# A change to a kernel

A Trainium2 kernel in Tile. Each change is traced through the code before it is run; then its result is given, and at the end why.

## The inputs

From the reference program:

~~~python
D_MODEL = 1024
BATCH = 1
SEQ = 256
DEPTH = 1
HEAD_DIM = 64
NSA_HEADS = 4
NSA_W = NSA_HEADS * HEAD_DIM
NSA_CMP_LEN = 32
NSA_CMP_STRIDE = 16
NSA_CMP_HIDDEN = 256
NSA_SEL_BLOCK = 64
NSA_TOPN = 16
NSA_WINDOW = 512
MOBA_HEADS = 4
MOBA_W = MOBA_HEADS * HEAD_DIM
MOBA_BLOCK = 256
MOBA_TOPK = 3
CONV_CH = 256
CONV_WIDTH = 31
HGRN_HEADS = 4
HGRN_KDIM = 64
HGRN_VDIM = 64
HGRN_W = HGRN_HEADS * HGRN_VDIM
HGRN_CHUNK = 64
MIX_WIDTH = NSA_W + MOBA_W + CONV_CH + HGRN_W
IN_WIDTHS = (NSA_W, HEAD_DIM, HEAD_DIM, HEAD_DIM, HEAD_DIM, HEAD_DIM, HEAD_DIM, 3 * NSA_HEADS,
             MOBA_W, MOBA_W, MOBA_W, 2 * CONV_CH, HGRN_W, HGRN_W, HGRN_W, HGRN_W)
IN_COLS = NSA_W + 6 * HEAD_DIM + 3 * NSA_HEADS + 3 * MOBA_W + 2 * CONV_CH + 4 * HGRN_W
D_FF = 4 * D_MODEL
REL_BUCKETS = 32
REL_MAX_EXACT = 16
REL_MAX_DIST = 128
N_ATTN_HEADS = NSA_HEADS + MOBA_HEADS
Q_BLOCK = 128
LN_EPS = 1e-5
RMS_EPS = 1e-6
BIG = 1e9
DEEPNORM_ALPHA = (2 * DEPTH) ** 0.25
~~~

The reference program's inputs, by name, type and shape:

~~~text
x: float32 [1, 256, 1024]
w_in: float32 [1, 1024, 2956]
nsa_cmp_pe: float32 [1, 2, 32, 64]
nsa_cmp_w1: float32 [1, 2, 2048, 256]
nsa_cmp_b1: float32 [1, 2, 256]
nsa_cmp_w2: float32 [1, 2, 256, 64]
conv_dw_w: float32 [1, 31, 256]
conv_dw_b: float32 [1, 256]
conv_ln_g: float32 [1, 256]
conv_ln_b: float32 [1, 256]
conv_pw_w: float32 [1, 256, 256]
hgrn_lb_logits: float32 [1, 256]
hgrn_norm_g: float32 [1, 256]
w_out: float32 [1, 1024, 1024]
ln1_g: float32 [1, 1024]
ln1_b: float32 [1, 1024]
w_ff1: float32 [1, 1024, 4096]
w_ff2: float32 [1, 4096, 1024]
ln2_g: float32 [1, 1024]
ln2_b: float32 [1, 1024]
rel_bias: float32 [8, 32]
~~~

## The kernel

This version passes the check below.

~~~python
from contextlib import ExitStack
import numpy as np
import concourse.bass as bass
import concourse.tile as tile
from concourse import mybir
from concourse._compat import with_exitstack
F32 = mybir.dt.float32
F32R = mybir.dt.float32r
U32 = mybir.dt.uint32
AF = mybir.ActivationFunctionType
ALU = mybir.AluOpType
PSUM = bass.MemoryType.PSUM
DRAM = bass.MemoryType.DRAM
P = 128
S = 256
D = 1024
KT = D // P
D_FF = 4096
NC_CMP = 15
LEVELS = (32, 16, 8, 4, 2, 1)
ALPHA = 2.0 ** 0.25
LN_EPS = 1e-5
RMS_EPS = 1e-6
BIG = 3.0e38
C_ID, C_MEAN, C_BLK, C_HOT, C_LEV = 0, 128, 256, 384, 768
C_END = C_LEV + 64 * len(LEVELS)
R_DW, R_DB, R_CG, R_CB, R_HG, R_G1, R_B1, R_PE, R_BC = 0, 62, 64, 66, 68, 70, 78, 86, 118
R_END = 122
def shape_constants():
    c = np.zeros((P, C_END), np.float32)
    c[:, C_ID:C_ID + P] = np.eye(P)
    c[:, C_MEAN:C_MEAN + P] = 1.0 / 256.0
    for a in (0, 64):
        c[a:a + 64, C_BLK + a:C_BLK + a + 64] = 1.0 / 64.0
    d = np.arange(383) - 127
    n = np.maximum(d, 1)
    large = 16 + (np.log(n / 16.0) / np.log(8.0) * 16 + 1e-9).astype(np.int64)
    bucket = np.where(d < 16, np.maximum(d, 0), np.minimum(large, 31))
    bucket = np.where(d < 0, 32, bucket)
    c[bucket, C_HOT + np.arange(383)] = -1.0
    s = np.arange(P)[:, None]
    for i, b in enumerate(LEVELS):
        up = np.arange(P).reshape(-1, 2, b)[:, 1].reshape(1, -1)
        ok = (s // (2 * b) == up // (2 * b)) & (s % (2 * b) < b)
        c[:, C_LEV + 64 * i:C_LEV + 64 * (i + 1)] = ok
    return c
@with_exitstack
def layer(ctx, tc, I, const, out):
    nc = tc.nc
    V, A, T, G = nc.vector, nc.scalar, nc.tensor, nc.gpsimd
    cst = ctx.enter_context(tc.tile_pool(name="cst", bufs=1))
    raws = ctx.enter_context(tc.tile_pool(name="raws", bufs=5))
    his = ctx.enter_context(tc.tile_pool(name="his", bufs=3))
    los = ctx.enter_context(tc.tile_pool(name="los", bufs=3))
    wk = ctx.enter_context(tc.tile_pool(name="wk", bufs=1))
    dr = ctx.enter_context(tc.tile_pool(name="dr", bufs=1, space=DRAM))
    ps = ctx.enter_context(tc.tile_pool(name="ps", bufs=1, space=PSUM))
    def at_(rank):
        tc.cur_priority = int(rank * 10000)
    BUFS = dict(h=8, c=3, a=6)
    def t2_(tag, name, dt=F32):
        return wk.tile([P, 2, S], dt, name=name, tag=tag, bufs=BUFS[tag])
    def log_sigmoid(dst, z):
        A.activation(dst, z, AF.Abs)
        A.activation(dst, dst, AF.Exp, scale=-1.0)
        A.activation(dst, dst, AF.Ln, bias=1.0)
        V.scalar_tensor_tensor(dst, z, 0.0, dst, op0=ALU.min, op1=ALU.subtract)
    def bank(tag, shape, bufs):
        return ps.tile(shape, F32, name=tag, tag=tag, bufs=bufs)
    def mmbank():
        return bank("mm", [P, 2, S], 2)
    def tbank(shape):
        return bank("tt", shape, 2)
    def hbank(shape):
        return bank("hg", shape, 2)
    def abank(shape):
        return bank("acc", shape, 2)
    x = I["x"][0]
    def load_x(tiles, halves):
        for c in range(0, D, D // halves):
            for t in range(2):
                nc.sync.dma_start(tiles[t][:, c:c + D // halves], x[P * t:P * t + P, c:c + D // halves])
        return tiles
    cc = cst.tile([P, C_END], F32, name="cc")
    xn = load_x([wk.tile([P, D], F32, name="xn", tag="t4", bufs=3) for _ in range(2)], 2)
    nc.scalar.dma_start(cc[:, :C_MEAN], const[:, :C_MEAN])
    nc.gpsimd.dma_start(cc[:, C_MEAN:], const[:, C_MEAN:])
    A.preload_act_table_set("natural_log_exp_and_others")
    ident = cc[:, C_ID:C_ID + P]
    mean_m = cc[:, C_MEAN:C_MEAN + P]
    blk_m = cc[:, C_BLK:C_BLK + P]
    rows = cst.tile([P, P], F32, name="rows")
    for r0, n, name in ((R_DW, 62, "conv_dw_w"), (R_DB, 2, "conv_dw_b"), (R_CG, 2, "conv_ln_g"),
                        (R_CB, 2, "conv_ln_b"), (R_HG, 2, "hgrn_norm_g"), (R_G1, 8, "ln1_g"),
                        (R_B1, 8, "ln1_b"), (R_PE, 32, "nsa_cmp_pe"), (R_BC, 4, "nsa_cmp_b1")):
        ap = I[name]
        G.dma_start(rows[r0:r0 + n, :], bass.AP(tensor=ap.tensor, offset=ap.offset, ap=[[P, n], [1, P]]))
    relb = cst.tile([8, 32], F32, name="relb")
    G.dma_start(relb, I["rel_bias"])
    class Weight:
        def __init__(self, rank, shape, pieces, step):
            at_(rank)
            a, b = shape
            self.raw = raws.tile([P, 2048], F32, name="raw")[:, :a * b].rearrange("p (a b) -> p a b", a=a)
            for i, j, k, l, src in pieces:
                nc.sync.dma_start(self.raw[:, i:j, k:l], src)
            self.h = his.tile([P, 2048], F32R, name="hi")[:, :a * b].rearrange("p (a b) -> p a b", a=a)
            self.l = los.tile([P, 2048], F32R, name="lo")[:, :a * b].rearrange("p (a b) -> p a b", a=a)
            for i in range(0, a, step):
                j = min(a, i + step)
                A.activation(self.h[:, i:j], self.raw[:, i:j], AF.Copy)
                V.tensor_tensor(self.l[:, i:j], self.raw[:, i:j], self.h[:, i:j].bitcast(F32), op=ALU.subtract)
    def w_cols(rank, w, *ranges, step=4):
        w = w.rearrange("(k p) n -> p k n", p=P)
        pieces, o = [], 0
        for a, b in ranges:
            pieces += [(k, k + step, o, o + b - a, w[:, k:k + step, a:b]) for k in range(0, KT, step)]
            o += b - a
        return Weight(rank, (KT, o), pieces, step)
    def w_rows(rank, w, r0, n):
        w = w[r0:r0 + n * P, :].rearrange("(k p) n -> p k n", p=P)
        return Weight(rank, (n, w.shape[2]), [(0, n, 0, w.shape[2], w)], 1)
    chunk_no = iter(range(100))
    def in_cols(*ranges, step=4):
        c = next(chunk_no)
        w = w_cols(R_SPLIT + c, I["w_in"][0], *ranges, step=step)
        w.rank = R_PROJ + c
        return w
    R_SPLIT, R_EVAC, R_HGRN, R_CONV, R_CMP, R_NSA, R_MOBA, R_PROJ, R_TAPS, R_WO = (
        100, 150, 200, 210, 215, 220, 230, 300, 400, 500)
    R_NORM, R_ACT, R_FSPLIT, R_FF = 600, 640, 650, 700
    xh = wk.tile([P, KT, S], F32R, name="xh", tag="xh")
    xl = wk.tile([P, KT, S], F32R, name="xl", tag="xl")
    for k in range(0, KT, 2):
        pt = (tbank if k % 4 else hbank)([P, 2, S])
        for i in range(2):
            for t in range(2):
                T.transpose(pt[:, i, P * t:P * t + P], xn[t][:, P * (k + i):P * (k + i) + P], ident)
        A.activation(xh[:, k:k + 2], pt, AF.Copy)
        V.tensor_tensor(xl[:, k:k + 2], pt, xh[:, k:k + 2].bitcast(F32), op=ALU.subtract)
    def proj_t(w, tiles=2):
        at_(w.rank)
        dst = mmbank()
        for i in range(tiles):
            for k in range(KT):
                h, l = w.h[:, k, P * i:P * i + P], w.l[:, k, P * i:P * i + P]
                T.matmul(dst[:, i], h, xh[:, k], start=(k == 0), stop=False)
                T.matmul(dst[:, i], h, xl[:, k], start=False, stop=False)
                T.matmul(dst[:, i], l, xh[:, k], start=False, stop=(k == KT - 1))
        at_(R_EVAC)
        return dst
    def proj_n(w):
        at_(w.rank)
        n = w.h.shape[2]
        dst = mmbank()
        for t in range(2):
            for k in range(KT):
                h, l = xh[:, k, P * t:P * t + P], xl[:, k, P * t:P * t + P]
                T.matmul(dst[:, t, :n], h, w.h[:, k], start=(k == 0), stop=False)
                T.matmul(dst[:, t, :n], h, w.l[:, k], start=False, stop=False)
                T.matmul(dst[:, t, :n], l, w.h[:, k], start=False, stop=(k == KT - 1))
        at_(R_EVAC)
        return dst
    def evac(tag, name, src, scale=1.0):
        dst = t2_(tag, name)
        A.activation(dst, src, AF.Copy, scale=scale)
        return dst
    mixh = wk.tile([P, KT, S], F32R, name="mixh")
    mixl = wk.tile([P, KT, S], F32R, name="mixl")
    def mixed(k, src):
        pairs = [(mixh[:, 2 * k:2 * k + 2], mixl[:, 2 * k:2 * k + 2], src)] if not isinstance(src, list) else [
            (mixh[:, 2 * k + p], mixl[:, 2 * k + p], src[p]) for p in range(2)]
        for h, l, v in pairs:
            A.activation(h, v, AF.Copy)
            V.tensor_tensor(l, v, h.bitcast(F32), op=ALU.subtract)
    flat = lambda t: t.rearrange("p a s -> p (a s)")
    at_(R_HGRN)
    pr = hbank([P, R_END])
    T.transpose(pr, rows[:R_END, :], ident[:R_END, :R_END])
    cols = cst.tile([P, R_END], F32, name="cols")
    V.tensor_copy(cols, pr)
    eps_rms = cst.tile([P, 1], F32, name="eps_rms")
    G.memset(eps_rms, RMS_EPS)
    eps_ln = cst.tile([P, 1], F32, name="eps_ln")
    G.memset(eps_ln, LN_EPS)
    def half_tiles(r):
        return [(t, p, slice(64 * r, 64 * r + 64)) for t in range(2) for p in range(2)]
    cg_w = in_cols((1676, 1932), step=2)
    ca_w = in_cols((1420, 1676))
    at_(R_CONV)
    hc = wk.tile([P, 2, 30 + S], F32, name="hc")
    G.memset(hc[:, :, :30], 0.0)
    pcg = proj_t(cg_w)
    tg = t2_("c", "tg")
    log_sigmoid(tg, pcg)
    A.activation(tg, tg, AF.Exp)
    pca = proj_t(ca_w)
    V.tensor_tensor(hc[:, :, 30:], tg, pca, op=ALU.mult)
    at_(R_TAPS)
    yc = t2_("c", "yc")
    for k in range(31):
        for i in range(2):
            w = cols[:, R_DW + 2 * k + i:R_DW + 2 * k + i + 1]
            if k == 0:
                V.tensor_scalar(yc[:, i], hc[:, i, k:k + S], w, cols[:, R_DB + i:R_DB + i + 1],
                                op0=ALU.mult, op1=ALU.add)
            else:
                V.scalar_tensor_tensor(yc[:, i], hc[:, i, k:k + S], w, yc[:, i], op0=ALU.mult, op1=ALU.add)
    at_(R_HGRN + 2)
    relT = cst.tile([33, 8], F32, name="relT")
    pb = hbank([32, 8])
    T.transpose(pb, relb, ident[:8, :8])
    V.memset(relT[32:33, :], -BIG)
    V.tensor_copy(relT[:32, :], pb)
    pb2 = hbank([8, 384])
    T.matmul(pb2, relT, cc[:33, C_HOT:C_HOT + 384], start=True, stop=True)
    relv = cst.tile([8, 384], F32, name="relv")
    V.tensor_copy(relv, pb2)
    rel_d = dr.tile([8, 384], F32, name="rel_d")
    G.dma_start(rel_d, relv)
    toep = cst.tile([P, 8, S], F32, name="toep", tag="gb", bufs=1)
    G.dma_start(toep, bass.AP(tensor=rel_d.tensor, offset=rel_d.offset, ap=[[1, P], [384, 8], [1, S]]))
    def neg_bias(h0, nh, first, step, n):
        a = toep[:, h0, S - 1 - first:]
        dims = [list(a.ap[0])] + ([[2 * S, nh]] if nh > 1 else []) + [[-step, n]]
        return bass.AP(tensor=a.tensor, offset=a.offset, ap=dims)
    n1_w = in_cols((256, 448), (512, 576))
    n2_w = in_cols((448, 512), (576, 652))
    pk = proj_t(n1_w)
    kvc = wk.tile([P, S], F32, name="kvc")
    kk = [wk.tile([P, S], F32, name=f"kk{i}") for i in range(2)]
    ksw = [wk.tile([P, S], F32, name=f"ksw{i}") for i in range(2)]
    A.activation(kvc, pk[:, 0], AF.Copy)
    V.tensor_copy(ksw[0], pk[:, 1])
    for i in range(2):
        G.memset(kk[i][:, S - 1:], 0.0)
        G.dma_start(kk[i][:64, :], kvc[64 * i:64 * i + 64, :])
        G.dma_start(kk[i][64:, :S - 1], kvc[64 * i:64 * i + 64, 1:])
    G.dma_start(ksw[1][:64, :], ksw[0][64:, :])
    G.dma_start(ksw[1][64:, :], ksw[0][:64, :])
    qn_w = in_cols((0, 256))
    pn = proj_n(n2_w)
    vn = wk.tile([P, 2, 140], F32, name="vn")
    A.activation(vn, pn[:, :, :140], AF.Copy)
    at_(R_NSA)
    gate = wk.tile([P, 2, 4, 3], F32, name="gate")
    gflat = gate.rearrange("p t h f -> p t (h f)")
    log_sigmoid(gflat, vn[:, :, 128:140])
    A.activation(gate, gate, AF.Exp)
    def scores(qT, kT, hb):
        res = []
        for t in range(2):
            n = P * (t + 1)
            pr_ = wk.tile([P, 4, n], F32, name=f"p{t}", tag="t4" if t else "a", bufs=3 if t else BUFS["a"])
            mx = wk.tile([P, 4], F32, name=f"mx{t}", tag=f"mx{t}", bufs=2)
            sm = wk.tile([P, 4], F32, name=f"sm{t}", tag=f"sm{t}", bufs=2)
            for r in range(2):
                pp = tbank([P, 2, n])
                q = slice(64 * r, 64 * r + 64)
                for h in (r, r + 2):
                    T.matmul(pp[:, h // 2], qT[q, h // 2, P * t:P * t + P], kT(h)[q, :n], start=True, stop=True)
                for h in (r, r + 2):
                    V.tensor_tensor_reduce(out=pr_[:, h], in0=pp[:, h // 2], in1=neg_bias(hb + h, 1, S - n, 1, n),
                                           op0=ALU.add, op1=ALU.min, scale=1.0, scalar=BIG, accum_out=mx[:, h:h + 1])
            for h in range(4):
                A.activation(pr_[:, h], pr_[:, h], AF.Exp, scale=-1.0, bias=mx[:, h:h + 1], accum_out=sm[:, h:h + 1])
            res.append((pr_, sm))
        return res
    def weigh(res, g):
        for t in range(2):
            pr_, sm = res[t]
            V.reciprocal(sm, sm)
            if g is not None:
                V.tensor_tensor(sm, sm, gate[:, t, :, g], op=ALU.mult)
            for h in range(4):
                A.activation(pr_[:, h], pr_[:, h], AF.Copy, scale=sm[:, h:h + 1])
    def p_trans(res):
        p0 = wk.tile([P, 4, S], F32, name="pt0", tag="t4", bufs=3)
        p1 = wk.tile([P, 4, P], F32, name="pt1", tag="a", bufs=BUFS["a"])
        for dst, t, s in ((p0[:, :, :P], 0, 0), (p0[:, :, P:], 1, 0), (p1, 1, 1)):
            pt_ = tbank([P, 4, P])
            for h in range(4):
                T.transpose(pt_[:, h], res[t][0][:, h, P * s:P * s + P], ident)
            A.activation(dst, pt_, AF.Copy)
        return p0, p1
    def pv(po, pts, vv, first, last):
        p0, p1 = pts
        for p in range(2):
            for r in range(2):
                h = 2 * p + r
                o = po[p][64 * r:64 * r + 64]
                T.matmul(o, vv(0, h), p0[:, h], start=first, stop=False)
                T.matmul(o[:, P:], vv(1, h), p1[:, h], start=False, stop=last)
    qn = evac("a", "qn", proj_t(qn_w), -0.125)
    f_w = in_cols((2188, 2444))
    q_w = in_cols((1932, 2188))
    pz = proj_t(f_w)
    at_(R_HGRN)
    logf = t2_("h", "logf")
    log_sigmoid(logf, pz)
    kf = t2_("h", "kf")
    V.tensor_tensor(kf, logf, pz, op=ALU.subtract)
    A.activation(kf, kf, AF.Exp)
    scan_m = cst.tile([P, 2 * S], F32, name="scan_m")
    G.memset(scan_m, 1.0)
    G.memset(scan_m.rearrange("p (a b) -> p a b", b=64)[:, :, 0:1], 0.0)
    cum = t2_("h", "cum")
    V.tensor_tensor_scan(flat(cum), scan_m, flat(logf), 0.0, op0=ALU.mult, op1=ALU.add)
    i_w = in_cols((2444, 2700))
    qf = evac("h", "qf", proj_t(q_w))
    g_w = in_cols((2700, 2956))
    iv = evac("h", "iv", proj_n(i_w))
    at_(R_CMP)
    blk = [wk.tile([P, 16, 32], F32, name=f"blk{i}", tag="c", bufs=BUFS["c"]) for i in range(2)]
    for i in range(2):
        G.memset(blk[i], 0.0)
        src = bass.AP(tensor=kk[i].tensor, offset=kk[i].offset, ap=[list(kk[i].ap[0]), [2, 16], [16, NC_CMP]])
        pe = cols[:, R_PE + 16 * i:R_PE + 16 * i + 16]
        V.tensor_tensor(blk[i][:, :, :NC_CMP], src, pe[:, :, None].to_broadcast([P, 16, NC_CMP]), op=ALU.add)
    w1 = I["nsa_cmp_w1"][0]
    ph = abank([P, S])
    for c in range(2):
        chunk = []
        for i in range(2):
            raw = raws.tile([P, 2048], F32, name="raw").rearrange("p (a b) -> p a b", a=8)
            nc.sync.dma_start(raw, w1[i, 1024 * c:1024 * c + 1024, :].rearrange("(k p) n -> p k n", p=P))
            chunk.append(raw)
        for j in range(8):
            for i in range(2):
                a = 64 * i + 32 * (j % 2)
                T.matmul(ph[a:a + 32, :], blk[i][:, 8 * c + j, :], chunk[i][:, j, :],
                         start=(c == 0 and j < 2), stop=(c == 1 and j >= 6))
    w2 = cst.tile([P, 2, 2, 64], F32, name="w2")
    G.dma_start(w2, I["nsa_cmp_w2"][0].rearrange("i (k p) n -> p i k n", p=P))
    w2k = cst.tile([P, 2, 2, 64], F32, name="w2k")
    for r in range(2):
        G.tensor_copy(w2k[:, :, r, :], w2[:, 0])
    hid = wk.tile([P, S], F32, name="hid", tag="s1", bufs=2)
    A.activation(hid, ph, AF.Copy)
    pht = abank([P, 2, 2, 32])
    selr = cst.tile([P, 2, 32], F32, name="selr")
    for i in range(2):
        V.tensor_tensor(selr[:, i], ident[:, 64 * i:64 * i + 32], ident[:, 64 * i + 32:64 * i + 64], op=ALU.add)
    for c in range(2):
        T.matmul(pht[:, c], hid[:, P * c:P * c + P], selr, start=True, stop=True)
    u = wk.tile([P, 2, 2, 32], F32, name="u")
    b1 = cols[:, R_BC:R_BC + 4].rearrange("p (i c) -> p c i", i=2)
    V.tensor_tensor(u, pht, b1[:, :, :, None].to_broadcast([P, 2, 2, 32]), op=ALU.add)
    u2 = wk.tile([P, 2, 2, 32], F32, name="u2")
    u3 = wk.tile([P, 2, 2, 32], F32, name="u3")
    c0 = 2.0 * float(np.sqrt(2.0 / np.pi))
    V.tensor_tensor(u2, u, u, op=ALU.mult)
    V.tensor_scalar(u2, u2, 0.044715 * c0, c0, op0=ALU.mult, op1=ALU.add)
    V.tensor_tensor(u2, u2, u, op=ALU.mult)
    log_sigmoid(u3, u2)
    A.activation(u3, u3, AF.Exp)
    V.tensor_tensor(u3, u3, u, op=ALU.mult)
    hv4 = wk.tile([P, 2, 4, 32], F32, name="hv4")
    V.tensor_copy(hv4, u3[:, :, 1][:, :, None].to_broadcast([P, 2, 4, 32]))
    pkc = abank([P, 2, 64])
    for c in range(2):
        T.matmul(pkc[:, 0, :32], w2k[:, c].rearrange("p r n -> p (r n)"), u3[:, c, 0, :], start=(c == 0), stop=(c == 1))
    for c in range(2):
        T.matmul(pkc[:, 1], hv4[:, c].rearrange("p r n -> p (r n)"), w2[:, 1, c], start=(c == 0), stop=(c == 1))
    kcT = wk.tile([P, 32], F32, name="kcT")
    V.tensor_copy(kcT, pkc[:, 0, :32])
    vc4 = wk.tile([P, 64], F32, name="vc4")
    V.tensor_copy(vc4, pkc[:, 1])
    at = wk.tile([P, 2, 4, P], F32, name="at")
    a01 = t2_("h", "a01").rearrange("p a (b s) -> p (a b) s", b=2)
    def lev_split(t, b):
        v = flat(t).rearrange("p (n u b) -> p n u b", u=2, b=b)
        return v[:, :, 0], v[:, :, 1]
    def hgrn_exp(b):
        dd = t2_("h", "dd")
        lo, up = lev_split(cum, b)
        dlo, dup = lev_split(dd, b)
        ref = lo[:, :, b - 1:b].to_broadcast(list(lo.shape))
        V.tensor_tensor(dlo, ref, lo, op=ALU.subtract)
        if b == 64:
            V.tensor_copy(dup, up)
        else:
            V.tensor_tensor(dup, up, ref, op=ALU.subtract)
        return dd
    def hgrn_qk(dd, b):
        A.activation(dd, dd, AF.Exp)
        qk = t2_("h", "qk")
        for o, e, a in zip(lev_split(qk, b), lev_split(dd, b), (lev_split(kf, b)[0], lev_split(qf, b)[1])):
            V.tensor_tensor(o, e, a, op=ALU.mult)
        return qk
    for r in range(2):
        pd = hbank([P, 4, P])
        for i, (t, p, q) in enumerate(half_tiles(r)):
            T.matmul(pd[:, i], qf[q, p, P * t:P * t + P], kf[q, p, P * t:P * t + P], start=True, stop=True)
        V.tensor_tensor(at[:, r], pd, ident[:, None, :].to_broadcast([P, 4, P]), op=ALU.mult)
    for li, b in enumerate(LEVELS):
        qk = hgrn_qk(hgrn_exp(b), b)
        up = lev_split(qk, b)[1].rearrange("p (a n) b -> p a n b", a=2)
        nb = 64 // b
        msk = cc[:, C_LEV + 64 * li:C_LEV + 64 * (li + 1)].bitcast(U32).rearrange("p (n b) -> p n b", b=b)
        for r in range(2):
            pl = hbank([P, 4, 64])
            for i, (t, p, q) in enumerate(half_tiles(r)):
                T.matmul(pl[:, i], qk[q, p, P * t:P * t + P], up[q, p, nb * t:nb * t + nb], start=True, stop=True)
            dst = at[:, r].rearrange("p a (n u b) -> p a n u b", u=2, b=b)[:, :, :, 1]
            V.copy_predicated(dst, msk[:, None].to_broadcast([P, 4, nb, b]), pl.rearrange("p a (n b) -> p a n b", b=b))
    dd = hgrn_exp(64)
    last = lambda c: cum[:, :, 64 * c + 63:64 * c + 64].to_broadcast([P, 2, 64])
    cblk = lambda t, c: t[:, :, 64 * c:64 * c + 64]
    de = t2_("h", "de")
    V.tensor_tensor(cblk(de, 0), cblk(dd, 0), last(1), op=ALU.add)
    V.tensor_tensor(cblk(de, 1), last(1), cblk(cum, 1), op=ALU.subtract)
    V.tensor_copy(cblk(de, 2), cblk(cum, 2))
    V.tensor_tensor(cblk(de, 3), cblk(cum, 3), last(2), op=ALU.add)
    qk = hgrn_qk(dd, 64)
    for r in range(2):
        pl = hbank([64, 4, 64])
        for i, (t, p, q) in enumerate(half_tiles(r)):
            T.matmul(pl[:, i], qk[q, p, P * t:P * t + 64], qk[q, p, P * t + 64:P * t + P], start=True, stop=True)
        A.activation(at[:64, r, :, 64:], pl, AF.Copy)
    A.activation(de, de, AF.Exp)
    qk = t2_("h", "qk")
    V.tensor_tensor(qk[:, :, :P], de[:, :, :P], kf[:, :, :P], op=ALU.mult)
    V.tensor_tensor(qk[:, :, P:], de[:, :, P:], qf[:, :, P:], op=ALU.mult)
    for r in range(2):
        pl = hbank([P, 2, P])
        q = slice(64 * r, 64 * r + 64)
        for p in range(2):
            T.matmul(pl[:, p], qk[q, p, :P], qk[q, p, P:], start=True, stop=True)
        A.activation(a01[:, r::2], pl, AF.Copy)
    pg = proj_t(g_w)
    gg = t2_("h", "gg")
    log_sigmoid(gg, pg)
    at_(R_HGRN + 1)
    po = [abank([P, S]) for _ in range(2)]
    for p in range(2):
        for r in range(2):
            h = 2 * p + r
            o = po[p][64 * r:64 * r + 64]
            vv = [iv[:, t, 64 * h:64 * h + 64] for t in range(2)]
            T.matmul(o[:, :P], vv[0], at[:, r, p], start=True, stop=True)
            T.matmul(o[:, P:], vv[0], a01[:, h], start=True, stop=False)
            T.matmul(o[:, P:], vv[1], at[:, r, 2 + p], start=False, stop=True)
    osq = t2_("h", "osq")
    for p in range(2):
        A.activation(osq[:, p], po[p], AF.Square)
    pm = hbank([P, 2, S])
    T.matmul(pm, blk_m, osq, start=True, stop=True)
    rs = t2_("h", "rs")
    A.activation(rs, pm, AF.Ln, bias=eps_rms)
    V.scalar_tensor_tensor(rs, rs, -0.5, gg, op0=ALU.mult, op1=ALU.add)
    A.activation(rs, rs, AF.Exp)
    for p in range(2):
        V.scalar_tensor_tensor(rs[:, p], po[p], cols[:, R_HG + p:R_HG + p + 1], rs[:, p], op0=ALU.mult, op1=ALU.mult)
    mixed(3, rs)
    at_(R_NSA + 1)
    pon = [abank([P, S]) for _ in range(2)]
    res = scores(qn, lambda h: ksw[h % 2], 0)
    weigh(res, 1)
    pv(pon, p_trans(res), lambda s, h: vn[:, s, 0:64], True, False)
    res = scores(qn, lambda h: ksw[1 - h % 2], 0)
    weigh(res, 2)
    pv(pon, p_trans(res), lambda s, h: vn[:, s, 64:128], False, False)
    pc = wk.tile([P, 2, 4, 32], F32, name="pc")
    G.memset(pc, 0.0)
    cm = wk.tile([P, 8], F32, name="cm")
    cs = wk.tile([P, 8], F32, name="cs")
    pcs = [tbank([P, 4, 32]) for _ in range(2)]
    for r in range(2):
        for i, (t, p, q) in enumerate(half_tiles(r)):
            T.matmul(pcs[r][:, i], qn[q, p, P * t:P * t + P], kcT[q, :], start=True, stop=True)
    for t in range(2):
        n = 15 if t else 7
        pct_, cmt, cst_ = pc[:, t, :, :n], cm[:, 4 * t:4 * t + 4], cs[:, 4 * t:4 * t + 4]
        for r in range(2):
            V.tensor_tensor(pc[:, t, r::2, :n], pcs[r][:, 2 * t:2 * t + 2, :n],
                            neg_bias(r, 2, 31 if t else 159, 16, n), op=ALU.add)
        V.tensor_reduce(out=cmt, in_=pct_, op=ALU.min, axis=mybir.AxisListType.X)
        V.tensor_scalar(cmt, cmt, 1.0e38, None, op0=ALU.min)
        V.tensor_tensor(pct_, cmt[:, :, None].to_broadcast([P, 4, n]), pct_, op=ALU.subtract)
        A.activation(pct_, pct_, AF.Exp)
        V.tensor_reduce(out=cst_, in_=pct_, op=ALU.add, axis=mybir.AxisListType.X)
        V.tensor_scalar(cst_, cst_, 1e-30, None, op0=ALU.max)
        V.reciprocal(cst_, cst_)
        V.tensor_tensor(cst_, cst_, gate[:, t, :, 0], op=ALU.mult)
        V.tensor_tensor(pct_, pct_, cst_[:, :, None].to_broadcast([P, 4, n]), op=ALU.mult)
    pct = tbank([P, 2, P])
    for t in range(2):
        T.transpose(pct[:, t], pc[:, t].rearrange("p h n -> p (h n)"), ident)
    pcT = wk.tile([P, 2, P], F32, name="pcT", tag="s1", bufs=2)
    V.tensor_copy(pcT, pct)
    for p in range(2):
        for r in range(2):
            h = 2 * p + r
            T.matmul(pon[p][64 * r:64 * r + 64], vc4[32 * h:32 * h + 32, :],
                     pcT[32 * h:32 * h + 32].rearrange("p t s -> p (t s)"), start=False, stop=True)
    mixed(0, pon)
    at_(R_CONV + 1)
    pw = cst.tile([P, 2, S], F32, name="pw")
    G.dma_start(pw, I["conv_pw_w"][0].rearrange("(k p) n -> p k n", p=P))
    pmn = hbank([P, S])
    for i in range(2):
        T.matmul(pmn, mean_m, yc[:, i], start=(i == 0), stop=(i == 1))
    V.tensor_tensor(yc, yc, pmn[:, None, :].to_broadcast([P, 2, S]), op=ALU.subtract)
    ysq = t2_("c", "ysq")
    A.activation(ysq, yc, AF.Square)
    pvr = hbank([P, S])
    for i in range(2):
        T.matmul(pvr, mean_m, ysq[:, i], start=(i == 0), stop=(i == 1))
    rc = wk.tile([P, S], F32, name="rc", tag="s1", bufs=2)
    A.activation(rc, pvr, AF.Ln, bias=eps_ln)
    A.activation(rc, rc, AF.Exp, scale=-0.5)
    V.tensor_tensor(yc, yc, rc[:, None, :].to_broadcast([P, 2, S]), op=ALU.mult)
    for i in range(2):
        V.tensor_scalar(yc[:, i], yc[:, i], cols[:, R_CG + i:R_CG + i + 1], cols[:, R_CB + i:R_CB + i + 1],
                        op0=ALU.mult, op1=ALU.add)
    log_sigmoid(ysq, yc)
    A.activation(ysq, ysq, AF.Exp)
    V.tensor_tensor(yc, yc, ysq, op=ALU.mult)
    pco = hbank([P, 2, S])
    for o in range(2):
        for i in range(2):
            T.matmul(pco[:, o], pw[:, i, P * o:P * o + P], yc[:, i], start=(i == 0), stop=(i == 1))
    mixed(2, pco)
    qm_w = in_cols((652, 908))
    km_w = in_cols((908, 1164))
    qm = evac("a", "qm", proj_t(qm_w), -0.125)
    vm_w = in_cols((1164, 1420))
    km = evac("a", "km", proj_t(km_w))
    at_(R_MOBA)
    res = scores(qm, lambda h: km[:, h // 2], 4)
    weigh(res, None)
    pts = p_trans(res)
    vm = evac("a", "vm", proj_n(vm_w))
    at_(R_MOBA + 1)
    pom = [abank([P, S]) for _ in range(2)]
    pv(pom, pts, lambda s, h: vm[:, s, 64 * h:64 * h + 64], True, True)
    mixed(1, pom)
    order = (2, 3, 0, 1)
    wo = {k: w_rows(R_SPLIT + next(chunk_no), I["w_out"][0], 256 * k, 2) for k in order}
    def gain_bias(n):
        gb = cst.tile([P, 2, D], F32, name="gb", tag="gb", bufs=1)
        for i, c in enumerate("gb"):
            ap = I[f"ln{n}_{c}"]
            G.dma_start(gb[:, i], bass.AP(tensor=ap.tensor, offset=ap.offset, ap=[[0, P], [1, D]]))
        return gb
    at_(R_WO)
    gb1 = gain_bias(1)
    pwo = [[flat(mmbank()) for c in range(2)], [hbank([P, 512]) for c in range(2)]]
    for ki, k in enumerate(order):
        for t in range(2):
            for c in range(2):
                sl = slice(512 * c, 512 * c + 512)
                for j in range(2):
                    h, l = mixh[:, 2 * k + j, P * t:P * t + P], mixl[:, 2 * k + j, P * t:P * t + P]
                    T.matmul(pwo[t][c], h, wo[k].h[:, j, sl], start=(ki == 0 and j == 0), stop=False)
                    T.matmul(pwo[t][c], h, wo[k].l[:, j, sl], start=False, stop=False)
                    T.matmul(pwo[t][c], l, wo[k].h[:, j, sl], start=False, stop=(ki == 3 and j == 1))
    at_(R_SPLIT + next(chunk_no))
    x1 = raws.tile([P, 2, D], F32, name="raw")
    x1 = load_x([x1[:, t] for t in range(2)], 1)
    def norm(dst, res, banks):
        st = wk.tile([P, 2, 6], F32, name="st", tag="st", bufs=2)
        for c in range(2):
            V.scalar_tensor_tensor(dst[:, 512 * c:512 * c + 512], res[:, 512 * c:512 * c + 512], ALPHA, banks[c],
                                   op0=ALU.mult, op1=ALU.add)
            V.bn_stats(st[:, c], dst[:, 512 * c:512 * c + 512])
        mv = wk.tile([P, 2], F32, name="mv", tag="mv", bufs=2)
        V.bn_aggr(mv, st)
        y = wk.tile([P, 3], F32, name="nw", tag="nw", bufs=2)
        ve = y[:, 2:3]
        V.tensor_scalar(ve, mv[:, 1:2], LN_EPS, None, op0=ALU.add)
        A.activation(y[:, 0:1], ve, AF.Ln)
        A.activation(y[:, 0:1], y[:, 0:1], AF.Exp, scale=-0.5)
        V.scalar_tensor_tensor(y[:, 1:2], y[:, 0:1], y[:, 0:1], ve, op0=ALU.mult, op1=ALU.mult)
        V.tensor_scalar(y[:, 1:2], y[:, 1:2], -0.5, 1.5, op0=ALU.mult, op1=ALU.add)
        V.tensor_tensor(y[:, 0:1], y[:, 0:1], y[:, 1:2], op=ALU.mult)
        return mv[:, 0:1], y[:, 0:1]
    x1h = wk.tile([P, KT, S], F32R, name="x1h", tag="xh")
    x1l = wk.tile([P, KT, S], F32R, name="x1l", tag="xl")
    for t in range(2):
        at_(R_NORM + t)
        r = x1[t]
        mu, rstd = norm(r, r, pwo[t])
        for k0 in range(0, KT, 4):
            V.tensor_scalar(r[:, P * k0:P * k0 + 512], r[:, P * k0:P * k0 + 512], mu, rstd, op0=ALU.subtract, op1=ALU.mult)
            pt = abank([P, 4, P])
            f = wk.tile([P, 4, P], F32, name="f1", tag="h", bufs=BUFS["h"])
            for k in range(4):
                T.transpose(pt[:, k], r[:, P * (k0 + k):P * (k0 + k) + P], ident)
            hs = x1h[:, k0:k0 + 4, P * t:P * t + P]
            for k in range(4):
                gc, bc = cols[:, R_G1 + k0 + k:R_G1 + k0 + k + 1], cols[:, R_B1 + k0 + k:R_B1 + k0 + k + 1]
                A.activation(hs[:, k], pt[:, k], AF.Identity, scale=gc, bias=bc)
                V.tensor_scalar(f[:, k], pt[:, k], gc, bc, op0=ALU.mult, op1=ALU.add)
            V.tensor_tensor(x1l[:, k0:k0 + 4, P * t:P * t + P], f, hs.bitcast(F32), op=ALU.subtract)
        at_(R_FF + 50)
        V.tensor_tensor(r, r, gb1[:, 0], op=ALU.mult)
        V.tensor_tensor(r, r, gb1[:, 1], op=ALU.add)
    NG = D_FF // 256
    po2 = [[b([P, 512]) for c in range(2)] for b in (tbank, hbank)]
    def ff1(g):
        w = w_cols(R_FSPLIT + g, I["w_ff1"][0], (256 * g, 256 * g + 256))
        w2_ = w_rows(R_FSPLIT + g + 0.5, I["w_ff2"][0], 256 * g, 2)
        at_(R_FF + 2 * g)
        pf = mmbank()
        for i in range(2):
            for k in range(KT):
                h, l = w.h[:, k, P * i:P * i + P], w.l[:, k, P * i:P * i + P]
                T.matmul(pf[:, i], h, x1h[:, k], start=(k == 0), stop=False)
                T.matmul(pf[:, i], h, x1l[:, k], start=False, stop=False)
                T.matmul(pf[:, i], l, x1h[:, k], start=False, stop=(k == KT - 1))
        at_(R_ACT)
        sq = t2_("h", "fs")
        A.activation(sq, pf, AF.Relu)
        V.tensor_tensor(sq, sq, sq, op=ALU.mult)
        hh = t2_("h", "fh", F32R)
        A.activation(hh, sq, AF.Copy)
        ll = t2_("h", "fl", F32R)
        V.tensor_tensor(ll, sq, hh.bitcast(F32), op=ALU.subtract)
        return w2_, hh, ll
    def ff2(g, w, hh, ll):
        at_(R_FF + 2 * g + 3)
        for t in range(2):
            for i in range(2):
                h, l = hh[:, i, P * t:P * t + P], ll[:, i, P * t:P * t + P]
                for c in range(2):
                    sl = slice(512 * c, 512 * c + 512)
                    T.matmul(po2[t][c], h, w.h[:, i, sl], start=(g == 0 and i == 0), stop=False)
                    T.matmul(po2[t][c], h, w.l[:, i, sl], start=False, stop=False)
                    T.matmul(po2[t][c], l, w.h[:, i, sl], start=False, stop=(g == NG - 1 and i == 1))
    prev = ff1(0)
    for g in range(1, NG):
        cur = ff1(g)
        ff2(g - 1, *prev)
        prev = cur
    ff2(NG - 1, *prev)
    at_(R_FF + 60)
    gb2 = gain_bias(2)
    for t in range(2):
        at_(R_NORM + 10 + t)
        r = x1[t]
        mu, rstd = norm(r, r, po2[t])
        for c in range(2):
            sl = slice(512 * c, 512 * c + 512)
            V.scalar_tensor_tensor(r[:, sl], r[:, sl], mu, gb2[:, 0, sl], op0=ALU.subtract, op1=ALU.mult)
            V.scalar_tensor_tensor(r[:, sl], r[:, sl], rstd, gb2[:, 1, sl], op0=ALU.mult, op1=ALU.add)
            nc.sync.dma_start(out[0, P * t:P * t + P, sl], r[:, sl])
_INS = ["x", "w_in", "nsa_cmp_pe", "nsa_cmp_w1", "nsa_cmp_b1", "nsa_cmp_w2", "conv_dw_w", "conv_dw_b",
        "conv_ln_g", "conv_ln_b", "conv_pw_w", "hgrn_norm_g", "w_out", "ln1_g", "ln1_b", "w_ff1", "w_ff2",
        "ln2_g", "ln2_b", "rel_bias"]
def kernel(**inputs):
    import concourse.bacc as bacc
    from concourse.bass_utils import run_bass_kernel_spmd
    nc = bacc.Bacc("TRN2", target_bir_lowering=False, num_devices=1)
    arrays, aps = {}, {}
    for name in _INS:
        a = np.ascontiguousarray(inputs[name])
        arrays[f"in_{name}_dram"] = a
        aps[name] = nc.dram_tensor(f"in_{name}_dram", a.shape, mybir.dt.from_np(a.dtype), kind="ExternalInput").ap()
    c = shape_constants()
    arrays["in_const_dram"] = c
    const = nc.dram_tensor("in_const_dram", c.shape, F32, kind="ExternalInput").ap()
    out = nc.dram_tensor("out_0_dram", (1, S, D), F32, kind="ExternalOutput").ap()
    with tile.TileContext(nc, schedule_with_timeline_sim=True) as tc:
        layer(tc, aps, const, out)
    r = run_bass_kernel_spmd(nc, [arrays], core_ids=[0])
    return r.results[0]["out_0_dram"]
~~~

## The check

Each version is built for the chip and then run in the instruction-level simulator with its race detector on. The run must end, and the outputs must be finite and agree with the reference within bounds. A version can fail by a data race, a semaphore race, a deadlock, NaN or inf, wrong values, a read of memory that it has not written, or a refusal by the build. The simulator fills memory that was never written with NaN and refuses most reads of bytes that still belong to an earlier tile. Tile gives a tile its slot at its first write; tiles of one tag take their slots in the order in which the code first writes them, while other ready work may be reordered; a deadlock over slots is found when the kernel is built.

## Change 1, to the kernel above

~~~diff
--- before.py
+++ after.py
@@ -84,7 +84,9 @@
     cc = cst.tile([P, C_END], F32, name="cc")
     xn = load_x([wk.tile([P, D], F32, name="xn", tag="t4", bufs=3) for _ in range(2)], 2)
     nc.scalar.dma_start(cc[:, :C_MEAN], const[:, :C_MEAN])
-    nc.gpsimd.dma_start(cc[:, C_MEAN:], const[:, C_MEAN:])
+    relb = cst.tile([8, 32], F32, name="relb")
+    nc.scalar.dma_start(relb, I["rel_bias"])
+    nc.scalar.dma_start(cc[:33, C_HOT:C_LEV], const[:33, C_HOT:C_LEV])
     A.preload_act_table_set("natural_log_exp_and_others")
     ident = cc[:, C_ID:C_ID + P]
     mean_m = cc[:, C_MEAN:C_MEAN + P]
@@ -95,8 +97,8 @@
                         (R_B1, 8, "ln1_b"), (R_PE, 32, "nsa_cmp_pe"), (R_BC, 4, "nsa_cmp_b1")):
         ap = I[name]
         G.dma_start(rows[r0:r0 + n, :], bass.AP(tensor=ap.tensor, offset=ap.offset, ap=[[P, n], [1, P]]))
-    relb = cst.tile([8, 32], F32, name="relb")
-    G.dma_start(relb, I["rel_bias"])
+    G.dma_start(cc[:, C_MEAN:C_HOT], const[:, C_MEAN:C_HOT])
+    G.dma_start(cc[:, C_LEV:], const[:, C_LEV:])
     class Weight:
         def __init__(self, rank, shape, pieces, step):
             at_(rank)
@@ -174,38 +176,6 @@
             A.activation(h, v, AF.Copy)
             V.tensor_tensor(l, v, h.bitcast(F32), op=ALU.subtract)
     flat = lambda t: t.rearrange("p a s -> p (a s)")
-    at_(R_HGRN)
-    pr = hbank([P, R_END])
-    T.transpose(pr, rows[:R_END, :], ident[:R_END, :R_END])
-    cols = cst.tile([P, R_END], F32, name="cols")
-    V.tensor_copy(cols, pr)
-    eps_rms = cst.tile([P, 1], F32, name="eps_rms")
-    G.memset(eps_rms, RMS_EPS)
-    eps_ln = cst.tile([P, 1], F32, name="eps_ln")
-    G.memset(eps_ln, LN_EPS)
-    def half_tiles(r):
-        return [(t, p, slice(64 * r, 64 * r + 64)) for t in range(2) for p in range(2)]
-    cg_w = in_cols((1676, 1932), step=2)
-    ca_w = in_cols((1420, 1676))
-    at_(R_CONV)
-    hc = wk.tile([P, 2, 30 + S], F32, name="hc")
-    G.memset(hc[:, :, :30], 0.0)
-    pcg = proj_t(cg_w)
-    tg = t2_("c", "tg")
-    log_sigmoid(tg, pcg)
-    A.activation(tg, tg, AF.Exp)
-    pca = proj_t(ca_w)
-    V.tensor_tensor(hc[:, :, 30:], tg, pca, op=ALU.mult)
-    at_(R_TAPS)
-    yc = t2_("c", "yc")
-    for k in range(31):
-        for i in range(2):
-            w = cols[:, R_DW + 2 * k + i:R_DW + 2 * k + i + 1]
-            if k == 0:
-                V.tensor_scalar(yc[:, i], hc[:, i, k:k + S], w, cols[:, R_DB + i:R_DB + i + 1],
-                                op0=ALU.mult, op1=ALU.add)
-            else:
-                V.scalar_tensor_tensor(yc[:, i], hc[:, i, k:k + S], w, yc[:, i], op0=ALU.mult, op1=ALU.add)
     at_(R_HGRN + 2)
     relT = cst.tile([33, 8], F32, name="relT")
     pb = hbank([32, 8])
@@ -224,29 +194,6 @@
         a = toep[:, h0, S - 1 - first:]
         dims = [list(a.ap[0])] + ([[2 * S, nh]] if nh > 1 else []) + [[-step, n]]
         return bass.AP(tensor=a.tensor, offset=a.offset, ap=dims)
-    n1_w = in_cols((256, 448), (512, 576))
-    n2_w = in_cols((448, 512), (576, 652))
-    pk = proj_t(n1_w)
-    kvc = wk.tile([P, S], F32, name="kvc")
-    kk = [wk.tile([P, S], F32, name=f"kk{i}") for i in range(2)]
-    ksw = [wk.tile([P, S], F32, name=f"ksw{i}") for i in range(2)]
-    A.activation(kvc, pk[:, 0], AF.Copy)
-    V.tensor_copy(ksw[0], pk[:, 1])
-    for i in range(2):
-        G.memset(kk[i][:, S - 1:], 0.0)
-        G.dma_start(kk[i][:64, :], kvc[64 * i:64 * i + 64, :])
-        G.dma_start(kk[i][64:, :S - 1], kvc[64 * i:64 * i + 64, 1:])
-    G.dma_start(ksw[1][:64, :], ksw[0][64:, :])
-    G.dma_start(ksw[1][64:, :], ksw[0][:64, :])
-    qn_w = in_cols((0, 256))
-    pn = proj_n(n2_w)
-    vn = wk.tile([P, 2, 140], F32, name="vn")
-    A.activation(vn, pn[:, :, :140], AF.Copy)
-    at_(R_NSA)
-    gate = wk.tile([P, 2, 4, 3], F32, name="gate")
-    gflat = gate.rearrange("p t h f -> p t (h f)")
-    log_sigmoid(gflat, vn[:, :, 128:140])
-    A.activation(gate, gate, AF.Exp)
     def scores(qT, kT, hb):
         res = []
         for t in range(2):
@@ -291,7 +238,84 @@
                 o = po[p][64 * r:64 * r + 64]
                 T.matmul(o, vv(0, h), p0[:, h], start=first, stop=False)
                 T.matmul(o[:, P:], vv(1, h), p1[:, h], start=False, stop=last)
+    def half_tiles(r):
+        return [(t, p, slice(64 * r, 64 * r + 64)) for t in range(2) for p in range(2)]
+    qm_w = in_cols((652, 908), step=2)
+    km_w = in_cols((908, 1164))
+    qm = evac("a", "qm", proj_t(qm_w), -0.125)
+    vm_w = in_cols((1164, 1420))
+    km = evac("a", "km", proj_t(km_w))
+    at_(R_MOBA)
+    res = scores(qm, lambda h: km[:, h // 2], 4)
+    weigh(res, None)
+    pts = p_trans(res)
+    vm = evac("a", "vm", proj_n(vm_w))
+    at_(R_MOBA + 1)
+    pom = [abank([P, S]) for _ in range(2)]
+    pv(pom, pts, lambda s, h: vm[:, s, 64 * h:64 * h + 64], True, True)
+    mixed(1, pom)
+    at_(R_HGRN)
+    pr = hbank([P, R_END])
+    T.transpose(pr, rows[:R_END, :], ident[:R_END, :R_END])
+    cols = cst.tile([P, R_END], F32, name="cols")
+    V.tensor_copy(cols, pr)
+    eps_rms = cst.tile([P, 1], F32, name="eps_rms")
+    G.memset(eps_rms, RMS_EPS)
+    eps_ln = cst.tile([P, 1], F32, name="eps_ln")
+    G.memset(eps_ln, LN_EPS)
+    cg_w = in_cols((1676, 1932))
+    ca_w = in_cols((1420, 1676))
+    at_(R_CONV)
+    hc = wk.tile([P, 2, 30 + S], F32, name="hc")
+    G.memset(hc[:, :, :30], 0.0)
+    pcg = proj_t(cg_w)
+    tg = t2_("c", "tg")
+    log_sigmoid(tg, pcg)
+    A.activation(tg, tg, AF.Exp)
+    pca = proj_t(ca_w)
+    V.tensor_tensor(hc[:, :, 30:], tg, pca, op=ALU.mult)
+    at_(R_TAPS)
+    yc = t2_("c", "yc")
+    for k in range(31):
+        for i in range(2):
+            w = cols[:, R_DW + 2 * k + i:R_DW + 2 * k + i + 1]
+            if k == 0:
+                V.tensor_scalar(yc[:, i], hc[:, i, k:k + S], w, cols[:, R_DB + i:R_DB + i + 1],
+                                op0=ALU.mult, op1=ALU.add)
+            else:
+                V.scalar_tensor_tensor(yc[:, i], hc[:, i, k:k + S], w, yc[:, i], op0=ALU.mult, op1=ALU.add)
+    n1_w = in_cols((256, 448), (512, 576))
+    n2_w = in_cols((448, 512), (576, 652))
+    pk = proj_t(n1_w)
+    kvc = wk.tile([P, S], F32, name="kvc")
+    kk = [wk.tile([P, S], F32, name=f"kk{i}") for i in range(2)]
+    ksw = [wk.tile([P, S], F32, name=f"ksw{i}") for i in range(2)]
+    A.activation(kvc, pk[:, 0], AF.Copy)
+    V.tensor_copy(ksw[0], pk[:, 1])
+    for i in range(2):
+        G.memset(kk[i][:, S - 1:], 0.0)
+        G.dma_start(kk[i][:64, :], kvc[64 * i:64 * i + 64, :])
+        G.dma_start(kk[i][64:, :S - 1], kvc[64 * i:64 * i + 64, 1:])
+    G.dma_start(ksw[1][:64, :], ksw[0][64:, :])
+    G.dma_start(ksw[1][64:, :], ksw[0][:64, :])
+    qn_w = in_cols((0, 256))
+    pn = proj_n(n2_w)
+    vn = wk.tile([P, 2, 140], F32, name="vn")
+    A.activation(vn, pn[:, :, :140], AF.Copy)
+    at_(R_NSA)
+    gate = wk.tile([P, 2, 4, 3], F32, name="gate")
+    gflat = gate.rearrange("p t h f -> p t (h f)")
+    log_sigmoid(gflat, vn[:, :, 128:140])
+    A.activation(gate, gate, AF.Exp)
     qn = evac("a", "qn", proj_t(qn_w), -0.125)
+    at_(R_NSA + 1)
+    pon = [abank([P, S]) for _ in range(2)]
+    res = scores(qn, lambda h: ksw[h % 2], 0)
+    weigh(res, 1)
+    pv(pon, p_trans(res), lambda s, h: vn[:, s, 0:64], True, False)
+    res = scores(qn, lambda h: ksw[1 - h % 2], 0)
+    weigh(res, 2)
+    pv(pon, p_trans(res), lambda s, h: vn[:, s, 64:128], False, False)
     f_w = in_cols((2188, 2444))
     q_w = in_cols((1932, 2188))
     pz = proj_t(f_w)
@@ -318,7 +342,7 @@
         pe = cols[:, R_PE + 16 * i:R_PE + 16 * i + 16]
         V.tensor_tensor(blk[i][:, :, :NC_CMP], src, pe[:, :, None].to_broadcast([P, 16, NC_CMP]), op=ALU.add)
     w1 = I["nsa_cmp_w1"][0]
-    ph = abank([P, S])
+    ph = hbank([P, S])
     for c in range(2):
         chunk = []
         for i in range(2):
@@ -337,7 +361,7 @@
         G.tensor_copy(w2k[:, :, r, :], w2[:, 0])
     hid = wk.tile([P, S], F32, name="hid", tag="s1", bufs=2)
     A.activation(hid, ph, AF.Copy)
-    pht = abank([P, 2, 2, 32])
+    pht = hbank([P, 2, 2, 32])
     selr = cst.tile([P, 2, 32], F32, name="selr")
     for i in range(2):
         V.tensor_tensor(selr[:, i], ident[:, 64 * i:64 * i + 32], ident[:, 64 * i + 32:64 * i + 64], op=ALU.add)
@@ -357,7 +381,7 @@
     V.tensor_tensor(u3, u3, u, op=ALU.mult)
     hv4 = wk.tile([P, 2, 4, 32], F32, name="hv4")
     V.tensor_copy(hv4, u3[:, :, 1][:, :, None].to_broadcast([P, 2, 4, 32]))
-    pkc = abank([P, 2, 64])
+    pkc = hbank([P, 2, 64])
     for c in range(2):
         T.matmul(pkc[:, 0, :32], w2k[:, c].rearrange("p r n -> p (r n)"), u3[:, c, 0, :], start=(c == 0), stop=(c == 1))
     for c in range(2):
@@ -366,6 +390,40 @@
     V.tensor_copy(kcT, pkc[:, 0, :32])
     vc4 = wk.tile([P, 64], F32, name="vc4")
     V.tensor_copy(vc4, pkc[:, 1])
+    pc = wk.tile([P, 2, 4, 32], F32, name="pc")
+    G.memset(pc, 0.0)
+    cm = wk.tile([P, 8], F32, name="cm")
+    cs = wk.tile([P, 8], F32, name="cs")
+    pcs = [tbank([P, 4, 32]) for _ in range(2)]
+    for r in range(2):
+        for i, (t, p, q) in enumerate(half_tiles(r)):
+            T.matmul(pcs[r][:, i], qn[q, p, P * t:P * t + P], kcT[q, :], start=True, stop=True)
+    for t in range(2):
+        n = 15 if t else 7
+        pct_, cmt, cst_ = pc[:, t, :, :n], cm[:, 4 * t:4 * t + 4], cs[:, 4 * t:4 * t + 4]
+        for r in range(2):
+            V.tensor_tensor(pc[:, t, r::2, :n], pcs[r][:, 2 * t:2 * t + 2, :n],
+                            neg_bias(r, 2, 31 if t else 159, 16, n), op=ALU.add)
+        V.tensor_reduce(out=cmt, in_=pct_, op=ALU.min, axis=mybir.AxisListType.X)
+        V.tensor_scalar(cmt, cmt, 1.0e38, None, op0=ALU.min)
+        V.tensor_tensor(pct_, cmt[:, :, None].to_broadcast([P, 4, n]), pct_, op=ALU.subtract)
+        A.activation(pct_, pct_, AF.Exp)
+        V.tensor_reduce(out=cst_, in_=pct_, op=ALU.add, axis=mybir.AxisListType.X)
+        V.tensor_scalar(cst_, cst_, 1e-30, None, op0=ALU.max)
+        V.reciprocal(cst_, cst_)
+        V.tensor_tensor(cst_, cst_, gate[:, t, :, 0], op=ALU.mult)
+        V.tensor_tensor(pct_, pct_, cst_[:, :, None].to_broadcast([P, 4, n]), op=ALU.mult)
+    pct = tbank([P, 2, P])
+    for t in range(2):
+        T.transpose(pct[:, t], pc[:, t].rearrange("p h n -> p (h n)"), ident)
+    pcT = wk.tile([P, 2, P], F32, name="pcT", tag="s1", bufs=2)
+    V.tensor_copy(pcT, pct)
+    for p in range(2):
+        for r in range(2):
+            h = 2 * p + r
+            T.matmul(pon[p][64 * r:64 * r + 64], vc4[32 * h:32 * h + 32, :],
+                     pcT[32 * h:32 * h + 32].rearrange("p t s -> p (t s)"), start=False, stop=True)
+    mixed(0, pon)
     at = wk.tile([P, 2, 4, P], F32, name="at")
     a01 = t2_("h", "a01").rearrange("p a (b s) -> p (a b) s", b=2)
     def lev_split(t, b):
@@ -453,58 +511,16 @@
     for p in range(2):
         V.scalar_tensor_tensor(rs[:, p], po[p], cols[:, R_HG + p:R_HG + p + 1], rs[:, p], op0=ALU.mult, op1=ALU.mult)
     mixed(3, rs)
-    at_(R_NSA + 1)
-    pon = [abank([P, S]) for _ in range(2)]
-    res = scores(qn, lambda h: ksw[h % 2], 0)
-    weigh(res, 1)
-    pv(pon, p_trans(res), lambda s, h: vn[:, s, 0:64], True, False)
-    res = scores(qn, lambda h: ksw[1 - h % 2], 0)
-    weigh(res, 2)
-    pv(pon, p_trans(res), lambda s, h: vn[:, s, 64:128], False, False)
-    pc = wk.tile([P, 2, 4, 32], F32, name="pc")
-    G.memset(pc, 0.0)
-    cm = wk.tile([P, 8], F32, name="cm")
-    cs = wk.tile([P, 8], F32, name="cs")
-    pcs = [tbank([P, 4, 32]) for _ in range(2)]
-    for r in range(2):
-        for i, (t, p, q) in enumerate(half_tiles(r)):
-            T.matmul(pcs[r][:, i], qn[q, p, P * t:P * t + P], kcT[q, :], start=True, stop=True)
-    for t in range(2):
-        n = 15 if t else 7
-        pct_, cmt, cst_ = pc[:, t, :, :n], cm[:, 4 * t:4 * t + 4], cs[:, 4 * t:4 * t + 4]
-        for r in range(2):
-            V.tensor_tensor(pc[:, t, r::2, :n], pcs[r][:, 2 * t:2 * t + 2, :n],
-                            neg_bias(r, 2, 31 if t else 159, 16, n), op=ALU.add)
-        V.tensor_reduce(out=cmt, in_=pct_, op=ALU.min, axis=mybir.AxisListType.X)
-        V.tensor_scalar(cmt, cmt, 1.0e38, None, op0=ALU.min)
-        V.tensor_tensor(pct_, cmt[:, :, None].to_broadcast([P, 4, n]), pct_, op=ALU.subtract)
-        A.activation(pct_, pct_, AF.Exp)
-        V.tensor_reduce(out=cst_, in_=pct_, op=ALU.add, axis=mybir.AxisListType.X)
-        V.tensor_scalar(cst_, cst_, 1e-30, None, op0=ALU.max)
-        V.reciprocal(cst_, cst_)
-        V.tensor_tensor(cst_, cst_, gate[:, t, :, 0], op=ALU.mult)
-        V.tensor_tensor(pct_, pct_, cst_[:, :, None].to_broadcast([P, 4, n]), op=ALU.mult)
-    pct = tbank([P, 2, P])
-    for t in range(2):
-        T.transpose(pct[:, t], pc[:, t].rearrange("p h n -> p (h n)"), ident)
-    pcT = wk.tile([P, 2, P], F32, name="pcT", tag="s1", bufs=2)
-    V.tensor_copy(pcT, pct)
-    for p in range(2):
-        for r in range(2):
-            h = 2 * p + r
-            T.matmul(pon[p][64 * r:64 * r + 64], vc4[32 * h:32 * h + 32, :],
-                     pcT[32 * h:32 * h + 32].rearrange("p t s -> p (t s)"), start=False, stop=True)
-    mixed(0, pon)
     at_(R_CONV + 1)
     pw = cst.tile([P, 2, S], F32, name="pw")
     G.dma_start(pw, I["conv_pw_w"][0].rearrange("(k p) n -> p k n", p=P))
-    pmn = hbank([P, S])
+    pmn = mmbank()[:, 0]
     for i in range(2):
         T.matmul(pmn, mean_m, yc[:, i], start=(i == 0), stop=(i == 1))
     V.tensor_tensor(yc, yc, pmn[:, None, :].to_broadcast([P, 2, S]), op=ALU.subtract)
     ysq = t2_("c", "ysq")
     A.activation(ysq, yc, AF.Square)
-    pvr = hbank([P, S])
+    pvr = mmbank()[:, 0]
     for i in range(2):
         T.matmul(pvr, mean_m, ysq[:, i], start=(i == 0), stop=(i == 1))
     rc = wk.tile([P, S], F32, name="rc", tag="s1", bufs=2)
@@ -517,26 +533,12 @@
     log_sigmoid(ysq, yc)
     A.activation(ysq, ysq, AF.Exp)
     V.tensor_tensor(yc, yc, ysq, op=ALU.mult)
-    pco = hbank([P, 2, S])
+    pco = mmbank()
     for o in range(2):
         for i in range(2):
             T.matmul(pco[:, o], pw[:, i, P * o:P * o + P], yc[:, i], start=(i == 0), stop=(i == 1))
     mixed(2, pco)
-    qm_w = in_cols((652, 908))
-    km_w = in_cols((908, 1164))
-    qm = evac("a", "qm", proj_t(qm_w), -0.125)
-    vm_w = in_cols((1164, 1420))
-    km = evac("a", "km", proj_t(km_w))
-    at_(R_MOBA)
-    res = scores(qm, lambda h: km[:, h // 2], 4)
-    weigh(res, None)
-    pts = p_trans(res)
-    vm = evac("a", "vm", proj_n(vm_w))
-    at_(R_MOBA + 1)
-    pom = [abank([P, S]) for _ in range(2)]
-    pv(pom, pts, lambda s, h: vm[:, s, 64 * h:64 * h + 64], True, True)
-    mixed(1, pom)
-    order = (2, 3, 0, 1)
+    order = (1, 0, 2, 3)
     wo = {k: w_rows(R_SPLIT + next(chunk_no), I["w_out"][0], 256 * k, 2) for k in order}
     def gain_bias(n):
         gb = cst.tile([P, 2, D], F32, name="gb", tag="gb", bufs=1)
@@ -546,7 +548,7 @@
         return gb
     at_(R_WO)
     gb1 = gain_bias(1)
-    pwo = [[flat(mmbank()) for c in range(2)], [hbank([P, 512]) for c in range(2)]]
+    pwo = [[flat(mmbank()) for c in range(2)], [tbank([P, 512]) for c in range(2)]]
     for ki, k in enumerate(order):
         for t in range(2):
             for c in range(2):
@@ -584,7 +586,7 @@
         mu, rstd = norm(r, r, pwo[t])
         for k0 in range(0, KT, 4):
             V.tensor_scalar(r[:, P * k0:P * k0 + 512], r[:, P * k0:P * k0 + 512], mu, rstd, op0=ALU.subtract, op1=ALU.mult)
-            pt = abank([P, 4, P])
+            pt = (abank if k0 else hbank)([P, 4, P])
             f = wk.tile([P, 4, P], F32, name="f1", tag="h", bufs=BUFS["h"])
             for k in range(4):
                 T.transpose(pt[:, k], r[:, P * (k0 + k):P * (k0 + k) + P], ident)
~~~

### Trace

**Step 1, the hunks in order.**
1. Constants: `relb` and `cc[:33, C_HOT:C_LEV]` load from the scalar queue.
2. `cc[:, C_MEAN:C_HOT]` and `cc[:, C_LEV:]` load from gpsimd after the rows.
3. The `pr`/`cols`/eps/conv/taps block leaves its old place, so the rel-bias block comes first.
4. The n1/n2/qn/gate block moves down.
5. MoBA comes first (`qm_w` with `step=2`), then cols, conv, n1/n2/gate, `qn`, and the two NSA branches on `pon` (tag acc).
6. `ph`, `pht`, `pkc` go from tag acc to hg.
7. The compressed branch and `mixed(0, pon)` move ahead of HGRN's levels.
8. `pmn`, `pvr`, `pco` go from hg to mm.
9. `order = (1, 0, 2, 3)`; `pwo[1]` goes from hg to tt.
10. In the norm, `pt` uses hg for k0=0 and acc for k0=4.

**Step 2, constants.** Is every column of `cc` that is read also written? The offsets are ID 0, MEAN 128, BLK 256, HOT 384, LEV 768. The loads cover 0–128, 128–384, 384–768 on partitions 0–32, and 768 to the end. The only HOT reader is `T.matmul(pb2, relT, cc[:33, C_HOT:C_HOT + 384]`, which is 33 partitions and columns 384–767, exactly the loaded rectangle. Partitions 33–127 of HOT stay unwritten and nothing reads them. `mean_m`, `blk_m` and `msk` fall in the two gpsimd loads. The four rectangles do not overlap, so their mutual order is immaterial. `relb` is now created before `T.transpose(pb, relb, ...)`, and its single old load is removed. A plain DMA from the scalar queue is legal; the Trainium skill's DMA page names Sync and Scalar as the hardware-generated path.

**Step 3, names.** Does moved code use a name before it exists? MoBA needs `scores`, `weigh`, `p_trans`, `pv`, `neg_bias` and `toep`, all above it. `weigh(res, None)` never touches `gate`, because of `if g is not None`. `half_tiles` is redefined before its first use, in `pcs`. `cols` precedes conv, `blk`, `b1` and the norm; MoBA has no use of it. `pon`, `gate`, `qn` and `kcT` all exist before the compressed branch. `ksw` and `vn` are written before the NSA branches. `order` holds each of 0–3 once, and `wo[k]` pairs with `mixh[:, 2*k + j]` by key. Nothing is left dangling.

**Step 4, tag acc (2 slots).** First writes in code order are `pom` ×2, `pon` ×2, `po` ×2, then norm's `pt` for k0=4. Could `pon` hold both slots while its last matmuls wait on something that needs acc? Those matmuls need `vc4` and `pcT`, and through `pcs` need `kcT`. That chain is `ph`, `pht`, `pkc`, now `hbank`, then `pcs` and `pct` in tt. None uses acc. Had the three stayed in acc, the cycle would be real; `ph = hbank([P, S])` and its two sisters close it. `po` waits for `mixed(0, pon)`, which does not depend on HGRN's output.

**Step 5, tag hg (2 slots).** The order is split k=0, k=4, `pb`, `pb2`, `pr`, `ph`, `pht`, `pkc`, `pd` ×2, the levels, the carried blocks, `pm`, `pt` (k0=0) for t=0 and t=1, then `po2[1]` ×2. `ph` is released by `hid`, `pht` by `u`, `pkc` by `kcT` and `vc4`. Each is released by code that precedes the next demand. `po2[1]` follows the two norm transposes, and `ff2` needs `x1h` complete anyway.

**Step 6, tag tt (2 slots).** Split k=2, 6; MoBA `pp` for four trips and three transposes; the same twice for NSA; `pcs` ×2; `pct`; `pwo[1]` ×2; `po2[0]` ×2. `pcs[0]` and `pcs[1]` fill both slots and are freed by the `pc` additions before `pct`. `pwo[1]` is freed by norm t=1, which reads `banks[c]` before `x1h` is finished, so `po2[0]` comes later without a cycle.

**Step 7, tag mm (2 slots).** The order is qm, km, vm, cg, ca, n1, n2, qn, f, q, i, g, `pmn`, `pvr`, `pco`, `pwo[0]` ×2, then `pf` ×16. The vm bank is held until `vm` gets an "a" slot after `pt1`; `pt1` needs only qm, km and `toep`, all earlier. `pg` is held until `gg` is written, which waits on HGRN's "h" tiles; those need qf, iv, kf and cum, evacuated earlier. `pmn` is `mmbank()[:, 0]`, a [P, 256] view at the head of a bank; `pmn[:, None, :]` indexes a view as `pe[:, :, None]` does. Each vector instruction that reads it has one PSUM input. The groups in `pco` are one after another: o=0 closes before the o=1 start clears the bank's bits, which loses no data since only bits are cleared, as the PSUM page states.

**Step 8, SBUF tags.** Tag a (6): qm, km, p0, pt1, vm, qn, then p0, pt1, p0, pt1; the seventh takes qm's slot, free after MoBA's scores. Tag t4 (3): xn0, xn1, p1, pt0, p1, pt0, p1, pt0; the fourth takes xn0's slot after the split, the sixth takes MoBA's p1 after its transposes. Tag c (3): tg, yc, blk0, blk1, ysq; blk1 follows tg's last read into `hc`, ysq follows blk0. Tag s1 (2): hid, pcT, rc; rc waits for hid's slot and, by the order of the tag, for pcT's first write. Tag h keeps its old relative order. Tag gb (1): `toep` is last read by the compressed `neg_bias`, before gb1.

**Step 9, weights.** The hi/lo slots number 3. Through g at most three splits are outstanding, since each projection releases one. The four w1 raws come after g's raw, which is released by its own split, and g's hi slot comes from f or q, projected without any CMP result. Of the four `wo`, the fourth hi waits until key 1's matmuls finish; these need `mixed(1)` and the four `pwo` banks, none of which needs the fourth. `step=2` gives four pieces covering k 0–7 and four splits.

**Step 10, accumulation in `pon`.** Does moving the compressed matmuls disturb the flags? The window branch's `first=True` issues start on `o` of 256 columns on partitions 64r to 64r+63. The r=0 and r=1 regions occupy different quadrants, so neither start clears the other. Selection uses `first=False`, and the compressed matmuls use `start=False, stop=True`. The bank has no other tile until `mixed(0, pon)` ends, so the sums are kept. In `pwo`, the start sits at `ki == 0 and j == 0`, once per bank, whichever key is first; the sum is only reordered.

**Step 11, weighing.** No fault was found: loads cover reads, names precede uses, and each tag drains in code order. The riskiest access is `pon` holding both acc slots across the CMP chain, closed by `pkc = hbank([P, 2, 64])` with its sisters. What remains is a slot interaction in the scheduler not visible in the code. The forecast is a pass.

Verdict before the run: it passes the check (chance of passing: 90 in 100).

### Result

The version passed the check.

## Why change 1 passed

A near version deadlocked:

~~~text
DeadlockException: Deadlock detected!
Tile gb_1597 (needed by I-1598, InstDMACopy from kernel.py::547) is waiting for a slot of tag 'gb' (without tag= or offset=, a tile's tag is its name) of pool 'cst' (bufs=1); all of that tag's slots are held by toep_142.
Tile acc_1163 (needed by I-1168, InstMatmult from kernel.py::355) is waiting for a slot of tag 'acc' (without tag= or offset=, a tile's tag is its name) of pool 'ps' (bufs=2); all of that tag's slots are held by acc_807, acc_808.
Tile ysq_1541 (needed by I-1542, InstActivation from kernel.py::522) is waiting for a slot of tag 'c' of pool 'wk' (bufs=3); all of that tag's slots are held by blk0_1157, blk1_1158, yc_541.
[cut]
~~~

From that version to this one:

~~~diff
--- before.py
+++ after.py
@@ -343,5 +343,5 @@
         V.tensor_tensor(blk[i][:, :, :NC_CMP], src, pe[:, :, None].to_broadcast([P, 16, NC_CMP]), op=ALU.add)
     w1 = I["nsa_cmp_w1"][0]
-    ph = abank([P, S])
+    ph = hbank([P, S])
     for c in range(2):
         chunk = []
@@ -362,5 +362,5 @@
     hid = wk.tile([P, S], F32, name="hid", tag="s1", bufs=2)
     A.activation(hid, ph, AF.Copy)
-    pht = abank([P, 2, 2, 32])
+    pht = hbank([P, 2, 2, 32])
     selr = cst.tile([P, 2, 32], F32, name="selr")
     for i in range(2):
@@ -382,5 +382,5 @@
     hv4 = wk.tile([P, 2, 4, 32], F32, name="hv4")
     V.tensor_copy(hv4, u3[:, :, 1][:, :, None].to_broadcast([P, 2, 4, 32]))
-    pkc = abank([P, 2, 64])
+    pkc = hbank([P, 2, 64])
     for c in range(2):
         T.matmul(pkc[:, 0, :32], w2k[:, c].rearrange("p r n -> p (r n)"), u3[:, c, 0, :], start=(c == 0), stop=(c == 1))
~~~

The place most easily broken is tag acc, with two slots. After the reorder, `pon = [abank([P, S]) for _ in range(2)]` is first written by the first `pv(pon, ...)` call, and both slots stay taken until `mixed(0, pon)`. Before that, the last matmuls into `pon` read `vc4` and `pcT`; `pcT` comes from `pc`, whose scores read `kcT`. `kcT` and `vc4` are copies of `pkc`, which needs `u3`, hence `pht`, hence `hid`, hence `ph`.

In the near version `ph`, `pht` and `pkc` were `abank` tiles, so `ph` waited for a slot that `pon` could free only after `pkc`: a cycle. The message fits: acc_1163, needed by an InstMatmult, waits while acc_807 and acc_808 hold all slots. Counted from the hunk header that starts at line 343, kernel.py::355 is the matmul into `ph`; acc_807 and acc_808, numbered between yc_541 and blk0_1157, are the two `pon` tiles. The other two printed waits follow from it: `toep` holds gb because the compressed `neg_bias` reads cannot run, and `blk0`, `blk1` are held because the matmuls into `ph` cannot.

`ph = hbank([P, S])` and its two sisters take the chain out of acc. Tag hg is drained in code order: `hid` frees `ph`, `u` frees `pht`, `kcT` and `vc4` free `pkc`. The deciding rule, that a tag has `bufs` slots and each is freed only after all accessors of its tile, is Tile's own; the message shows both acc slots held.

On a chip. No chip run of this version is shown, and a pass in the simulator leaves that open.

The trace in hindsight. The forecast was right. Step 4 decided it: it named the cycle through acc and the three `hbank` lines that close it, which is what the near version's message shows. Step 9's "Through g at most three splits are outstanding" is true but loose: in code order the largest count is two, qm and km, then km and vm, cg and ca, and so on to i and g, within the 3 hi/lo slots. Step 10's names "window" for the first branch and "Selection" for the second have no support in the printed code, which numbers the two only by gate index 1 and 2; its argument about the flags needs only their order and stands. The pass settles the closing doubt of step 11 about the scheduler.

To carry over. When a reorder makes accumulators hold every PSUM slot of a tag until a later producer chain finishes, check that no tile of that chain takes the same tag.
